# A change to a kernel

A Trainium2 kernel in Tile for eight cores. Each change is traced through the code before it is run; then its result is given, and at the end why.

## The inputs

From the reference program:

~~~python
D_MODEL = 1024
BATCH = 1
SEQ = 512
DEPTH = 1
MOBA_HEADS = 8
MOBA_HEAD_DIM = 64
MOBA_BLOCK = 256
MOBA_TOPK = 3
MOBA_QCHUNK = 64
SWA_Q_HEADS = 8
SWA_KV_HEADS = 2
SWA_HEAD_DIM = 64
SWA_WINDOW = 128
SWA_BLOCK = 128
MEM_HEADS = 4
MEM_HEAD_DIM = 128
MEM_LEN = 256
NUM_BUCKETS = 32
MAX_EXACT = NUM_BUCKETS // 2
REL_MAX_DISTANCE = 128
N_SELF_HEADS = MOBA_HEADS + SWA_Q_HEADS
FFN_HIDDEN = 2816
CONV_WIDTH = 3
RMS_EPS = 1e-6
MOBA_W = MOBA_HEADS * MOBA_HEAD_DIM
SWA_QW = SWA_Q_HEADS * SWA_HEAD_DIM
SWA_KVW = SWA_KV_HEADS * SWA_HEAD_DIM
MEM_W = MEM_HEADS * MEM_HEAD_DIM
IN_SPLITS = (MOBA_W, MOBA_W, MOBA_W, SWA_QW, SWA_KVW, SWA_KVW, MEM_W, D_MODEL, D_MODEL, D_MODEL)
IN_WIDTH = 3 * MOBA_W + SWA_QW + 2 * SWA_KVW + MEM_W + 3 * D_MODEL
kernel_name = "hybrid_moba_swa_mem_convffn"
_drawn_inputs = setup_float32
def setup_float32(seed: int = 0) -> dict:
    key = jax.random.key(0)
    ks = jax.random.split(key, 20)
    L, D, F = DEPTH, D_MODEL, FFN_HIDDEN
    return {
        "x": _normal(ks[0], (BATCH, SEQ, D), 1.0),
        "mem": _normal(ks[1], (BATCH, MEM_LEN, D), 1.0),
        "norm_mix_pre": 1.0 + _normal(ks[2], (L, D), 0.05),
        "norm_mix_post": 1.0 + _normal(ks[3], (L, D), 0.05),
        "norm_ffn_pre": 1.0 + _normal(ks[4], (L, D), 0.05),
        "norm_ffn_post": 1.0 + _normal(ks[5], (L, D), 0.05),
        "norm_mem": 1.0 + _normal(ks[6], (L, D), 0.05),
        "w_in": _normal(ks[7], (L, D, IN_WIDTH), D ** -0.5),
        "rel_bias": _normal(ks[8], (NUM_BUCKETS, N_SELF_HEADS), 0.3),
        "swa_sinks": _normal(ks[9], (L, SWA_Q_HEADS), 1.0),
        "w_mem_kv": _normal(ks[10], (L, D, 2 * MEM_W), D ** -0.5),
        "w_branch_moba": _normal(ks[11], (L, MOBA_W, D), MOBA_W ** -0.5),
        "w_branch_swa": _normal(ks[12], (L, SWA_QW, D), SWA_QW ** -0.5),
        "w_branch_mem": _normal(ks[13], (L, MEM_W, D), MEM_W ** -0.5),
        "w_out": _normal(ks[14], (L, D, D), D ** -0.5),
        "w_ffn_up": _normal(ks[15], (L, D, 2 * F), D ** -0.5),
        "ffn_conv_w": _normal(ks[16], (L, CONV_WIDTH, 2 * F), CONV_WIDTH ** -0.5),
        "ffn_conv_b": _normal(ks[17], (L, 2 * F), 0.02),
        "w_ffn_down": _normal(ks[18], (L, F, D), F ** -0.5),
    }
def setup_float32(seed=0):
    import zlib
    import numpy as np
    out = dict(_drawn_inputs(seed))
    spreads = {}
    factors = {'ffn_conv_b': 3.461}
    for name, (base, spread) in spreads.items():
        noise = np.random.default_rng([zlib.crc32(name.encode()), seed]).standard_normal(out[name].shape)
        drawn = base * np.exp(spread * noise) if base else spread * noise
        out[name] = __import__('jax').numpy.asarray(drawn.astype(out[name].dtype))
    for name, factor in factors.items():
        out[name] = (out[name] * factor).astype(out[name].dtype)
    return out
def setup_inputs():
    return {k: jnp.asarray(v).astype(jnp.bfloat16) for k, v in setup_float32(0).items()}
~~~

## The kernel

This version passes the check below.

~~~python
import math
import ml_dtypes
import numpy as np
import concourse.bass as bass
from concourse import mybir
BF = mybir.dt.bfloat16
F32 = mybir.dt.float32
ACTF = mybir.ActivationFunctionType
ALU = mybir.AluOpType
AX = mybir.AxisListType
MASK = -1.0e30
EPS = 1e-6
def input_shard_spec():
    return {"x": (None, ("core_a", "core_b", "hbm"), None), "mem": (None, ("core_a", "core_b", "hbm"), None)}
def _bucket(n):
    n = max(n, 0)
    if n < 16:
        return n
    v = np.float32(np.log(np.float32(n) / np.float32(16)).astype(np.float32)) / np.float32(math.log(8.0)) * np.float32(16)
    return min(16 + int(v), 31)
def _onehots():
    oh = np.zeros((33, 1024), np.float32)
    for m in range(640):
        d = 511 - m
        oh[_bucket(d) if d >= 0 else 32, m] = 1.0
    for m in range(384):
        d = 255 - m
        oh[_bucket(d) if 0 <= d < 128 else 32, 640 + m] = 1.0
    return oh.astype(ml_dtypes.bfloat16)
def kernel(tc, ins, outs):
    nc = tc.nc
    out = outs[0]
    RG = [list(range(8))]
    from contextlib import ExitStack
    with ExitStack() as es:
        pool = es.enter_context(tc.sbuf_pool(name="sb", bufs=1))
        wk = es.enter_context(tc.sbuf_pool(name="wk", bufs=2))
        pmm = es.enter_context(tc.psum_pool(name="pmm", bufs=4))
        ptp = es.enter_context(tc.psum_pool(name="ptp", bufs=2))
        pac = es.enter_context(tc.psum_pool(name="pac", bufs=2))
        dpool = es.enter_context(tc.tile_pool(name="dr", bufs=1, space=bass.MemoryType.DRAM))
        sy = nc.sync
        eye = np.eye(128, dtype=np.float32)
        ident_d = nc.inline_tensor(np.concatenate([eye, eye[::-1]], 1).astype(ml_dtypes.bfloat16), name="ident_c")
        oh_d = nc.inline_tensor(_onehots(), name="onehot_c")
        win = ins["w_in"][0]
        def wslice(src, off, n):
            return src[:, bass.ds(off, n)].rearrange("(k p) c -> p k c", p=128)
        def gate(load, dep):
            tc.add_manual_dep(load.ins, dep.ins.name, mybir.DependencyInfo(mybir.DependencyClass.Sync, mybir.DependencyReason.DATA), reason="load order")
            return load
        class Ordered:
            def __init__(self, eng):
                self.eng = eng
            def __getattr__(self, name):
                f = getattr(self.eng, name)
                def call(*a, **k):
                    return tc.keep_in_program_order(f(*a, **k))
                return call
        te, ve, ac_ = Ordered(nc.tensor), nc.vector, nc.scalar
        sa = nc.scalar
        xm = pool.tile([96, 1024], BF, name="xm")
        sy.dma_start(out=xm[0:64, :], in_=ins["x"][0])
        sa.dma_start(out=xm[64:96, :], in_=ins["mem"][0])
        pid = sy.partition_id()
        ident = pool.tile([128, 256], BF, name="ident")
        sa.dma_start(out=ident[:], in_=ident_d[:, :])
        gr = pool.tile([40, 128], BF, name="gr")
        rb = pool.tile([33, 16], BF, name="rb")
        ve.memset(rb[:], MASK)
        epst = pool.tile([128, 1], F32, name="epst")
        ve.memset(epst[:], EPS)
        wz = pool.tile([128, 512], BF, name="wz")
        ve.memset(wz[:], 0.0)
        ones = pool.tile([128, 128], BF, name="ones")
        ve.memset(ones[:], 1.0)
        def preload(func, src):
            dm = wk.tile([128, 1], F32, name="dm", bufs=2)
            ac_.activation(dm[0:src.shape[0]], src, func, scale=0.0)
        preload(ACTF.Sqrt, epst[:])
        nc.gpsimd.dma_start(out=rb[0:32, :], in_=ins["rel_bias"][:, :])
        oh = pool.tile([33, 1024], BF, name="oh")
        nc.gpsimd.dma_start(out=oh[:], in_=oh_d[:, :])
        for i, nm in enumerate(["norm_mix_pre", "norm_mem"]):
            nc.gpsimd.dma_start(out=gr[8 * i:8 * i + 8, :], in_=ins[nm][0].rearrange("(k p) -> k p", p=128))
        def warm(lhsT, n):
            pw = pac.tile([128, 512], F32, name="acc")
            for _ in range(n):
                te.matmul(pw[0:lhsT.shape[1]], lhsT, wz[:], start=True, stop=True)
        warm(wz[:, 0:128], 7)
        jrev = ident[:, 128:256]
        ident = ident[:, 0:128]
        kvh = pid // 4
        mh = pid // 2
        wA = pool.tile([128, 8, 128], BF, name="wA")
        wB = pool.tile([128, 8, 128], BF, name="wB")
        wV = pool.tile([128, 8, 128], BF, name="wV")
        sy.dma_start(out=wA[:, :, 0:64], in_=wslice(win, pid * 64, 64))
        sy.dma_start(out=wA[:, :, 64:128], in_=wslice(win, pid * 64 + 1536, 64))
        sy.dma_start(out=wB[:, :, 0:64], in_=wslice(win, pid * 64 + 512, 64))
        sy.dma_start(out=wB[:, :, 64:128], in_=wslice(win, kvh * 64 + 2048, 64))
        Tsw = pool.tile([128, 257], BF, name="Tsw")
        hTs = [pool.tile([128, 4, 512], BF, name=f"hT{i}") for i in range(2)]
        mT = pool.tile([128, 8, 256], BF, name="mT")
        bo = pool.tile([128, 9, 3, 64], BF, name="bo")
        sg = pool.tile([128, 24, 64], BF, name="sg")
        h2 = pool.tile([128, 8, 8, 64], BF, name="h2")
        ac = [pool.tile([128, 8, 64], BF, name=f"ac{j}") for j in range(3)]
        og = pool.tile([64, 2, 8, 512], BF, name="og")
        cc = es.enter_context(tc.collective(replica_groups=RG, shared_outs=[t[:] for t in (*hTs, mT, bo, sg, h2, og, *ac)], sems=13))
        sems = list(cc.sems)
        gc = pool.tile([128, 40], F32, name="gc")
        pg = ptp.tile([128, 128], BF, name="tp")
        te.transpose(pg[:, 0:16], gr[0:16], ident[0:16, 0:16])
        ve.tensor_copy(gc[:, 0:16], pg[:, 0:16])
        def gcol(i):
            return gc[:, 8 * i:8 * i + 8]
        U = pool.tile([16, 1024], BF, name="U")
        for c in range(2):
            pu = pmm.tile([128, 512], F32, name="mm")
            te.matmul(pu[0:16, :], rb[:], oh[:, 512 * c:512 * c + 512], start=True, stop=True)
            if c == 0:
                ac_.copy(U[:, 512 * c:512 * c + 512], pu[0:16, :])
            else:
                ve.tensor_copy(U[:, 512 * c:512 * c + 512], pu[0:16, :])
        ud = dpool.tile([16, 1024], BF, name="ud")
        sa.dma_start(out=ud[:], in_=U[:])
        Tmb = pool.tile([128, 512], BF, name="Tmb")
        ssa = pool.tile([96, 1], F32, name="ssa")
        ssb = pool.tile([96, 1], F32, name="ssb")
        junk = pool.tile([96, 1024], BF, name="junk")
        ac_.activation(junk[:, 0:512], xm[:, 0:512], ACTF.Square, accum_out=ssa[:])
        ve.scalar_tensor_tensor(junk[:, 512:1024], xm[:, 512:1024], 1.0, xm[:, 512:1024], op0=ALU.mult, op1=ALU.mult, accum_out=ssb[:])
        ve.tensor_tensor(ssa[:], ssa[:], ssb[:], op=ALU.add)
        ssr = pool.tile([96, 1], F32, name="ssr")
        ac_.activation(ssr[:], ssa[:], ACTF.Sqrt, bias=epst[0:96], scale=1.0 / 1024)
        ve.reciprocal(ssa[:], ssr[:])
        dg0 = pool.tile([96, 96], BF, name="dg0")
        ve.tensor_scalar(dg0[:], ident[0:96, 0:96], ssa[:], None, op0=ALU.mult)
        preload(ACTF.Exp, ssr[:])
        ho = pool.tile([128, 8, 64], BF, name="ho")
        mo = pool.tile([128, 8, 32], BF, name="mo")
        pts = []
        hos = []
        for i in range(2):
            ps = ptp.tile([128, 4, 96], F32, name="tp")
            pts.append(ps)
            for k in range(4):
                kk = 4 * i + k
                te.matmul(ps[:, k], xm[:, 128 * kk:128 * kk + 128], dg0[:], start=True, stop=True)
            hos.append(ve.tensor_tensor(ho[:, 4 * i:4 * i + 4], ps[:, :, 0:64], gcol(0)[:, 4 * i:4 * i + 4].unsqueeze(2).to_broadcast([128, 4, 64]), op=ALU.mult))
            n = cc.remote_dma_broadcast_einops(hTs[i][:], ho[:, 4 * i:4 * i + 4], remote_sem=sems[9 + i], repeat="R p k f -> S p k (R f)")
            cc.wait_inc(sems[9 + i], n, acquire=[hTs[i][:]])
        for i in range(2):
            mv = ve.tensor_tensor(mo[:, 4 * i:4 * i + 4], pts[i][:, :, 64:96], gcol(1)[:, 4 * i:4 * i + 4].unsqueeze(2).to_broadcast([128, 4, 32]), op=ALU.mult)
        n = cc.remote_dma_broadcast_einops(mT[:], mo[:], remote_sem=sems[11], repeat="R p k f -> S p k (R f)")
        cc.wait_inc(sems[11], n, acquire=[mT[:]])
        gate(sy.dma_start(out=wV[:, :, 0:64], in_=wslice(win, pid * 64 + 1024, 64)), hos[1])
        sy.dma_start(out=wV[:, :, 64:128], in_=wslice(win, kvh * 64 + 2176, 64))
        us = ud[bass.ds(pid + 8, 1), 640:896]
        sy.dma_start(out=Tsw[:, 0:256], in_=bass.AP(us.tensor, us.offset, [[1, 128], [1, 256]]))
        sy.dma_start(out=Tsw[:, 256:257], in_=ins["swa_sinks"][0:1, bass.ds(pid, 1)].to_broadcast([128, 1]))
        um = ud[bass.ds(pid, 1), 0:512]
        sy.dma_start(out=Tmb[:], in_=bass.AP(um.tensor, um.offset, [[1, 128], [1, 512]]))
        wG = pool.tile([128, 8, 384], BF, name="wG")
        gate(sy.dma_start(out=wG[:], in_=wslice(win, pid * 384 + 2816, 384)), mv)
        wQm = pool.tile([128, 8, 128], BF, name="wQm")
        sy.dma_start(out=wQm[:], in_=wslice(win, mh * 128 + 2304, 128))
        wKm = pool.tile([128, 8, 128], BF, name="wKm")
        sy.dma_start(out=wKm[:], in_=wslice(ins["w_mem_kv"][0], mh * 128, 128))
        wVm = pool.tile([128, 8, 64], BF, name="wVm")
        sy.dma_start(out=wVm[:], in_=wslice(ins["w_mem_kv"][0], pid * 64 + 512, 64))
        for i, nm in enumerate(["norm_mix_post", "norm_ffn_pre", "norm_ffn_post"]):
            sy.dma_start(out=gr[16 + 8 * i:24 + 8 * i, :], in_=ins[nm][0].rearrange("(k p) -> k p", p=128))
        cr = pool.tile([4, 2, 352], BF, name="cr")
        JW = [128, 128, 96]
        for hv in range(2):
            o = pid * 352 + hv * 2816
            sy.dma_start(out=cr[0:3, hv], in_=ins["ffn_conv_w"][0][:, bass.ds(o, 352)])
            sy.dma_start(out=cr[3:4, hv], in_=ins["ffn_conv_b"][0:1, bass.ds(o, 352)])
        wbr = pool.tile([128, 3, 4, 1024], BF, name="wbr", tag="wbr")
        wo = pool.tile([128, 8, 1024], BF, name="wo", tag="wo")
        wu = pool.tile([128, 8, 2, 352], BF, name="wu")
        wdr = ins["w_ffn_down"][0].rearrange("(r c) d -> r c d", c=352)
        wd = [None, None, None]
        def l_wbr(b, nm, dep):
            for h in range(2):
                gate(sy.dma_start(out=wbr[:, b, 2 * h:2 * h + 2], in_=ins[nm][0].rearrange("(k p) c -> p k c", p=128)[:, 2 * h:2 * h + 2]), dep)
        def l_wo(kk, dep):
            gate(sy.dma_start(out=wo[:, 2 * kk:2 * kk + 2], in_=ins["w_out"][0].rearrange("(k p) c -> p k c", p=128)[:, 2 * kk:2 * kk + 2]), dep)
        def l_wu(hv, dep):
            gate(sy.dma_start(out=wu[:, :, hv], in_=wslice(ins["w_ffn_up"][0], pid * 352 + hv * 2816, 352)), dep)
        def l_wd(j, tag, rhs, dep):
            if wd[j] is None:
                wd[j] = pool.tile([128, 8, 1024], BF, name=f"wd{j}", tag=tag)
            for rh in rhs:
                gate(sy.dma_start(out=wd[j][0:JW[j], 2 * rh:2 * rh + 2], in_=wdr[2 * rh:2 * rh + 2, 128 * j:128 * j + JW[j], :].rearrange("r p d -> p r d")), dep)
        warm(ho[:, 0:2].rearrange("p k f -> p (k f)"), 4)
        px = ptp.tile([128, 8, 64], BF, name="tp")
        for k in range(8):
            te.transpose(px[:, k], xm[0:64, 128 * k:128 * k + 128], ident[0:64, 0:64])
        xoT = pool.tile([128, 8, 64], BF, name="xoT")
        ve.tensor_copy(xoT[:], px[:])
        def hT(k):
            return hTs[k // 4][:, k % 4, :]
        def hTt(k, t):
            return hTs[k // 4][:, k % 4, 128 * t:128 * t + 128]
        qT = pool.tile([128, 512], BF, name="qT")
        kT = pool.tile([128, 512], BF, name="kT")
        vv = pool.tile([128, 4, 128], BF, name="vv")
        pq = pmm.tile([128, 512], F32, name="mm")
        pk = pmm.tile([128, 512], F32, name="mm")
        for kh in range(2):
            for p, w in ((pq, wA), (pk, wB)):
                for k in range(4 * kh, 4 * kh + 4):
                    te.matmul(p[:], w[:, k], hT(k), start=(k == 0), stop=(k == 7))
        ac_.mul(qT[:], pq[:], 0.125)
        ve.tensor_copy(kT[:], pk[:])
        pv = pmm.tile([128, 4, 128], F32, name="mm")
        for t in range(4):
            for k in range(8):
                te.matmul(pv[:, t], hTt(k, t), wV[:, k], start=(k == 0), stop=(k == 7))
        ac_.copy(vv[:], pv[:])
        oT = pool.tile([64, 8, 3, 64], BF, name="oT")
        qm = pool.tile([128, 512], BF, name="qm")
        km = pool.tile([128, 256], BF, name="km")
        vm = pool.tile([128, 2, 64], BF, name="vm")
        sgs = pool.tile([128, 3, 512], BF, name="sgs")
        def st_a(b, i):
            ps = pmm.tile([128, 512], F32, name="mm")
            extra, scale = 0, 1.0
            if b == 1:
                lo = max(0, i - 1)
                w = 128 * (i - lo + 1)
                extra = 1
                te.matmul(ps[:, 0:w + 1], jrev, Tsw[:, 256 - w:257], start=True, stop=False)
                te.matmul(ps[:, 0:w], qT[64:128, 128 * i:128 * i + 128], kT[64:128, 128 * lo:128 * i + 128], start=False, stop=True)
            elif b == 0:
                w = 128 * (i + 1)
                te.matmul(ps[:, 0:w], jrev, Tmb[:, 512 - w:512], start=True, stop=False)
                te.matmul(ps[:, 0:w], qT[0:64, 128 * i:128 * i + 128], kT[0:64, 0:w], start=False, stop=True)
            else:
                w = 256
                scale = 1.0 / math.sqrt(128.0)
                te.matmul(ps[:, 0:256], qm[:, 128 * i:128 * i + 128], km[:], start=True, stop=True)
            nm = wk.tile([128, 1], F32, name="nm", bufs=6)
            ve.tensor_reduce(nm[:], ps[:, 0:w + extra], axis=AX.X, op=ALU.max, negate=True)
            if scale != 1.0:
                ve.tensor_scalar(nm[:], nm[:], scale, None, op0=ALU.mult)
            rsum = wk.tile([128, 1], F32, name="rsum", bufs=6)
            P = wk.tile([128, 513], BF, name="P", bufs=4)
            ex = ac_.activation(P[:, 0:w + extra], ps[:, 0:w + extra], ACTF.Exp, bias=nm[:], scale=scale, accum_out=rsum[:])
            return [b, i, w // 128, P, rsum, None, ex]
        def st_b(st, ev):
            b, i, nb, P, rsum, _, _ = st
            rinv = wk.tile([128, 1], F32, name="rinv", bufs=3)
            ve.reciprocal(rinv[:], rsum[:])
            dg = wk.tile([128, 128], BF, name="dg", bufs=2)
            ve.tensor_scalar(dg[:], ident, rinv[:], None, op0=ALU.mult)
            pt = ptp.tile([128, 4, 128], F32, name="tp")
            for j in range(nb):
                te.matmul(pt[:, j], P[:, 128 * j:128 * j + 128], dg[:], start=True, stop=True)
            PT = wk.tile([128, 4, 128], BF, name="PT", bufs=4)
            if ev:
                ac_.copy(PT[:, 0:nb], pt[:, 0:nb])
            else:
                ve.tensor_copy(PT[:, 0:nb], pt[:, 0:nb])
            st[5] = PT
        pos = {}
        def st_c(st):
            b, i, nb, _, _, PT, _ = st
            if i == 0:
                pos[b] = pac.tile([64, 512], F32, name="acc")
            po = pos[b]
            for j in range(nb):
                if b == 1:
                    v = vv[:, max(0, i - 1) + j, 64:128]
                elif b == 0:
                    v = vv[:, j, 0:64]
                else:
                    v = vm[:, j]
                te.matmul(po[:, 128 * i:128 * i + 128], v, PT[:, j], start=(j == 0), stop=(j == nb - 1))
            if i == 3:
                held["ev"] = ve.tensor_scalar(oT[:, :, b, :], po[:].rearrange("p (s f) -> p s f", s=8), 0.5, None, op0=ALU.mult)
                src = oT[:, :, b, :]
                n = 0
                for p0, s0 in ((0, 1), (64, 0)):
                    n += cc.remote_dma_broadcast_einops(bo[p0:p0 + 64, s0:s0 + 8, b, :], src, remote_sem=sems[b], rearrange="R p S f -> S p R f")
                cc.wait_inc(sems[b], n, acquire=[bo[:, :, b, :]])
        held = {}
        def f_mq(h):
            if h == 0:
                held["mq"] = pmm.tile([128, 512], F32, name="mm")
            pq = held["mq"]
            for k in range(4 * h, 4 * h + 4):
                te.matmul(pq[:], wQm[:, k], hT(k), start=(k == 0), stop=(k == 7))
            if h == 1:
                ac_.copy(qm[:], pq[:])
        def f_mk():
            pk = pmm.tile([128, 256], F32, name="mm")
            for k in range(8):
                te.matmul(pk[:], wKm[:, k], mT[:, k], start=(k == 0), stop=(k == 7))
            ve.tensor_copy(km[:], pk[:])
        def f_mv():
            pv = pmm.tile([128, 2, 64], F32, name="mm")
            for t in range(2):
                for k in range(8):
                    te.matmul(pv[:, t], mT[:, k, 128 * t:128 * t + 128], wVm[:, k], start=(k == 0), stop=(k == 7))
            ve.tensor_copy(vm[:], pv[:])
        def f_gate(b, h):
            if h == 0:
                held["g"] = pmm.tile([128, 512], F32, name="mm")
            p = held["g"]
            for k in range(4 * h, 4 * h + 4):
                te.matmul(p[:], wG[:, k, 128 * b:128 * b + 128], hT(k), start=(k == 0), stop=(k == 7))
            if h == 1:
                ac_.activation(sgs[:, b], p[:], ACTF.Tanh, scale=0.5)
        def f_gsend():
            n = 0
            for b in range(3):
                n += cc.remote_dma_broadcast_einops(sg[:].rearrange("p (r b) f -> p r b f", b=3)[:, :, b, :], sgs[:, b].rearrange("p (s f) -> p s f", s=8), remote_sem=sems[3], rearrange="R p S f -> S p R f")
            cc.wait_inc(sems[3], n, acquire=[sg[:]])
        cw = pool.tile([128, 24], F32, name="cw")
        def f_small():
            pg2 = ptp.tile([128, 128], BF, name="tp")
            te.transpose(pg2[:, 0:40], gr[0:40], ident[0:40, 0:40])
            ve.tensor_copy(gc[:, 16:40], pg2[:, 16:40])
            pg3 = ptp.tile([128, 32], BF, name="tp")
            for hv in range(2):
                for j in range(3):
                    c0 = hv * 12 + j * 4
                    te.transpose(pg3[0:JW[j], c0:c0 + 4], cr[:, hv, 128 * j:128 * j + JW[j]], ident[0:4, 0:4])
            pg3v = pg3[:, 0:24].rearrange("p (h j c) -> p h j c", h=2, j=3)
            cwv = cw[:].rearrange("p (h j c) -> p h j c", h=2, j=3)
            ve.tensor_copy(cwv[:, :, 0:2], pg3v[:, :, 0:2])
            ve.tensor_copy(cwv[0:96, :, 2], pg3v[0:96, :, 2])
        tmp = {}
        def branch(b):
            p = pmm.tile([128, 8, 64], F32, name="mm")
            for d in range(8):
                for j in range(4):
                    te.matmul(p[:, d], wbr[:, b, j, 128 * d:128 * d + 128], bo[:, 2 * j + 1, b, :], start=(j == 0), stop=(j == 3))
            t = wk.tile([128, 8, 64], F32, name="mgt", tag="tf", bufs=6)
            ve.scalar_tensor_tensor(t[:], sg[:, 8 * b:8 * b + 8, :], 1.0, p[:], op0=ALU.add, op1=ALU.mult)
            tmp[b] = t
        blocks = [(b, i) for b in (1, 0, 2) for i in range(4)]
        fill = {0: lambda: f_gate(1, 0), 1: lambda: f_gate(1, 1), 2: lambda: f_gate(0, 0), 3: lambda: f_gate(0, 1), 4: lambda: f_mq(0), 5: lambda: f_mq(1),
                6: f_mk, 7: f_mv, 8: lambda: f_gate(2, 0), 9: lambda: f_gate(2, 1), 10: f_gsend, 11: f_small}
        ldl = {0: lambda d: l_wbr(1, "w_branch_swa", d), 1: lambda d: l_wbr(0, "w_branch_moba", d), 3: lambda d: l_wbr(2, "w_branch_mem", d),
               5: lambda d: l_wo(0, d), 6: lambda d: l_wo(1, d), 7: lambda d: l_wo(2, d), 8: lambda d: l_wo(3, d)}
        sts = []
        for s in range(len(blocks) + 3):
            if s < len(blocks):
                sts.append(st_a(*blocks[s]))
                if s in ldl:
                    ldl[s](sts[s][6])
            if s in fill:
                fill[s]()
            if 0 <= s - 2 < len(blocks):
                st_b(sts[s - 2], s % 2)
            if s - 2 == len(blocks) - 1:
                preload(ACTF.Sqrt, sts[-1][5][:, 0, 0:1])
            if s >= 3:
                st_c(sts[s - 3])
                if s == 10:
                    l_wu(0, held["ev"])
        l_wu(1, held["ev"])
        l_wd(0, "wd0", range(4), held["ev"])
        branch(1)
        branch(0)
        t01 = wk.tile([128, 8, 64], F32, name="mgt", tag="tf", bufs=6)
        ve.tensor_tensor(t01[:], tmp[1][:], tmp[0][:], op=ALU.add)
        mg = pool.tile([128, 8, 64], BF, name="mg")
        py = pac.tile([128, 8, 64], F32, name="acc")
        for h in range(2):
            p = pmm.tile([128, 4, 64], F32, name="mm")
            for d in range(4):
                for j in range(4):
                    bm = te.matmul(p[:, d], wbr[:, 2, j, 512 * h + 128 * d:512 * h + 128 * d + 128], bo[:, 2 * j + 1, 2, :], start=(j == 0), stop=(j == 3))
            t = wk.tile([128, 4, 64], F32, name="mgu", tag="tu", bufs=2)
            ve.scalar_tensor_tensor(t[:], sg[:, 16 + 4 * h:20 + 4 * h, :], 1.0, p[:], op0=ALU.add, op1=ALU.mult)
            mgi = ve.tensor_tensor(mg[:, 4 * h:4 * h + 4], t01[:, 4 * h:4 * h + 4], t[:], op=ALU.add)
        for h in range(2):
            for d in range(8):
                for k in range(4 * h, 4 * h + 4):
                    wom = te.matmul(py[:, d], wo[:, k, 128 * d:128 * d + 128], mg[:, k], start=(h == 0 and d == 0 and k == 0), stop=(h == 1 and d == 7 and k == 7), skip_group_check=True)
        def rms_bcast(src):
            sq = wk.tile([128, 8, 64], BF, name="sq")
            ac_.activation(sq[:], src, ACTF.Square)
            pn = ptp.tile([128, 64], F32, name="tp")
            for k in range(8):
                te.matmul(pn[:], ones[:], sq[:, k], start=(k == 0), stop=(k == 7))
            r = wk.tile([128, 64], F32, name="rb_")
            ac_.activation(r[:], pn[:], ACTF.Sqrt, bias=epst[:], scale=1.0 / 1024)
            held["r"] = r
            rb16 = wk.tile([128, 64], BF, name="rc_")
            with nc.allow_low_precision(reason="bf16 row scale"):
                ve.reciprocal(rb16[:], r[:])
            return rb16[:].unsqueeze(1).to_broadcast([128, 8, 64])
        def gb(i):
            return gcol(i).unsqueeze(2).to_broadcast([128, 8, 64])
        pgm = wk.tile([128, 8, 64], BF, name="pgm")
        x1 = pool.tile([128, 8, 64], BF, name="x1")
        r = rms_bcast(py[:])
        ve.tensor_tensor(pgm[:], py[:], gb(2), op=ALU.mult)
        ve.tensor_tensor(pgm[:], pgm[:], r, op=ALU.mult)
        x1i = ve.tensor_tensor(x1[:], pgm[:], xoT[:], op=ALU.add)
        r = rms_bcast(x1[:])
        preload(ACTF.Gelu_apprx_tanh, held["r"][:, 0:1])
        hg = wk.tile([128, 8, 64], BF, name="pgm")
        ve.tensor_tensor(hg[:], x1[:], gb(3), op=ALU.mult)
        h2o = pool.tile([128, 8, 64], BF, name="h2o")
        hi = ve.tensor_tensor(h2o[:], hg[:], r, op=ALU.mult)
        n = cc.remote_dma_broadcast_einops(h2[:].rearrange("p r k f -> p r (k f)"), h2o[:].rearrange("p k f -> p (k f)"), remote_sem=sems[4], repeat="R p f -> S p R f")
        cc.wait_inc(sems[4], n, acquire=[h2[:]])
        l_wd(1, "wo", range(4), hi)
        l_wd(2, "wbr", range(4), hi)
        warm(h2o[:, 0:2].rearrange("p k f -> p (k f)"), 10)
        x1T = pool.tile([64, 1024], BF, name="x1T")
        for j in range(3):
            w = JW[j]
            ts = []
            for hv in range(2):
                p = pmm.tile([128, 512], F32, name="mm")
                for k in range(8):
                    te.matmul(p[0:w], wu[:, k, hv, 128 * j:128 * j + w], h2[:, :, k, :], start=(k == 0), stop=(k == 7))
                c0 = hv * 12 + j * 4
                t = wk.tile([128, 512], F32, name="cv", tag="tf", bufs=6)
                ac_.activation(t[0:w], p[0:w], ACTF.Identity, bias=cw[0:w, c0 + 3:c0 + 4], scale=cw[0:w, c0 + 2:c0 + 3])
                ve.scalar_tensor_tensor(t[0:w, 1:512], p[0:w, 0:511], cw[0:w, c0 + 1:c0 + 2], t[0:w, 1:512], op0=ALU.mult, op1=ALU.add)
                ve.scalar_tensor_tensor(t[0:w, 2:512], p[0:w, 0:510], cw[0:w, c0:c0 + 1], t[0:w, 2:512], op0=ALU.mult, op1=ALU.add)
                ts.append(t)
            g = wk.tile([128, 512], F32, name="gl", tag="tf", bufs=6)
            ac_.activation(g[0:w], ts[0][0:w], ACTF.Gelu_apprx_tanh)
            a = wk.tile([128, 512], BF, name="aa")
            ve.tensor_tensor(a[0:w], g[0:w], ts[1][0:w], op=ALU.mult)
            n = cc.remote_dma_broadcast_einops(ac[j][0:w], a[0:w].rearrange("p (s f) -> p s f", s=8), remote_sem=sems[5 + j], rearrange="R p S f -> S p R f")
            cc.wait_inc(sems[5 + j], n, acquire=[ac[j][:]])
        preload(ACTF.Sqrt, g[0:96, 0:1])
        p2 = pac.tile([128, 8, 64], F32, name="acc")
        for j in range(3):
            w = JW[j]
            if j == 2:
                pf = ptp.tile([64, 8, 128], BF, name="tp")
                for k in range(8):
                    te.transpose(pf[:, k], x1[:, k], ident)
                ac_.copy(x1T[:], pf[:].rearrange("p k f -> p (k f)"))
            for d in range(8):
                for R in range(8):
                    te.matmul(p2[:, d], wd[j][0:w, R, 128 * d:128 * d + 128], ac[j][0:w, R], start=(j == 0 and R == 0 and d == 0), stop=(j == 2 and R == 7 and d == 7), skip_group_check=True)
        sq = wk.tile([128, 8, 64], BF, name="sq")
        ac_.activation(sq[:], p2[:], ACTF.Square)
        yg = wk.tile([128, 8, 64], BF, name="pgm")
        ve.tensor_tensor(yg[:], p2[:], gb(4), op=ALU.mult)
        pn = pac.tile([64, 1], F32, name="acc")
        for k in range(8):
            te.matmul(pn[:], sq[:, k], ones[:, 0:1], start=(k == 0), stop=(k == 7))
        rt = pool.tile([64, 1], F32, name="rt")
        ac_.activation(rt[:], pn[:], ACTF.Sqrt, bias=epst[0:64], scale=1.0 / 1024)
        ve.reciprocal(rt[:], rt[:])
        fo = pool.tile([64, 2, 512], BF, name="fo")
        for h in range(2):
            pf = ptp.tile([64, 4, 128], BF, name="tp")
            for k in range(4):
                te.transpose(pf[:, k], yg[:, 4 * h + k], ident)
            ve.scalar_tensor_tensor(fo[:, h], pf[:].rearrange("p k f -> p (k f)"), rt[:], x1T[:, 512 * h:512 * h + 512], op0=ALU.mult, op1=ALU.add)
            n = cc.remote_dma_broadcast_einops(og[:, h], fo[:, h], remote_sem=sems[8 if h == 0 else 12], repeat="R p f -> S p R f")
            cc.wait_inc(sems[8 if h == 0 else 12], n, acquire=[og[:, h]])
            sy.dma_start(out=out[0].rearrange("(r p) (h d) -> p h r d", p=64, h=2)[:, h], in_=og[:, h])
~~~

## The check

Each version is built for the chip and then run in the instruction-level simulator with its race detector on. The run must end, and the outputs must be finite and agree with the reference within bounds. A version can fail by a data race, a semaphore race, a deadlock, NaN or inf, wrong values, a read of memory that it has not written, or a refusal by the build. The simulator fills memory that was never written with NaN and refuses most reads of bytes that still belong to an earlier tile. Tile gives a tile its slot at its first write; tiles of one tag take their slots in the order in which the code first writes them, while other ready work may be reordered; a deadlock over slots is found when the kernel is built.

## Change 1, to the kernel above

~~~diff
--- before.py
+++ after.py
@@ -3,6 +3,7 @@
 import numpy as np
 import concourse.bass as bass
 from concourse import mybir
+from concourse.libnrt import TRN2_NUM_CORES_PER_NODE, PhysicalAddress, get_dma_mask_from_physical, logical_to_physical_core_id
 BF = mybir.dt.bfloat16
 F32 = mybir.dt.float32
 ACTF = mybir.ActivationFunctionType
@@ -78,16 +79,16 @@
             dm = wk.tile([128, 1], F32, name="dm", bufs=2)
             ac_.activation(dm[0:src.shape[0]], src, func, scale=0.0)
         preload(ACTF.Sqrt, epst[:])
+        for i, nm in enumerate(["norm_mix_pre", "norm_mem"]):
+            nc.gpsimd.dma_start(out=gr[8 * i:8 * i + 8, :], in_=ins[nm][0].rearrange("(k p) -> k p", p=128))
         nc.gpsimd.dma_start(out=rb[0:32, :], in_=ins["rel_bias"][:, :])
         oh = pool.tile([33, 1024], BF, name="oh")
         nc.gpsimd.dma_start(out=oh[:], in_=oh_d[:, :])
-        for i, nm in enumerate(["norm_mix_pre", "norm_mem"]):
-            nc.gpsimd.dma_start(out=gr[8 * i:8 * i + 8, :], in_=ins[nm][0].rearrange("(k p) -> k p", p=128))
         def warm(lhsT, n):
             pw = pac.tile([128, 512], F32, name="acc")
             for _ in range(n):
                 te.matmul(pw[0:lhsT.shape[1]], lhsT, wz[:], start=True, stop=True)
-        warm(wz[:, 0:128], 7)
+        warm(wz[:, 0:128], 9)
         jrev = ident[:, 128:256]
         ident = ident[:, 0:128]
         kvh = pid // 4
@@ -104,10 +105,10 @@
         mT = pool.tile([128, 8, 256], BF, name="mT")
         bo = pool.tile([128, 9, 3, 64], BF, name="bo")
         sg = pool.tile([128, 24, 64], BF, name="sg")
-        h2 = pool.tile([128, 8, 8, 64], BF, name="h2")
+        h2 = [pool.tile([128, 8, 4, 64], BF, name=f"h2{i}") for i in range(2)]
         ac = [pool.tile([128, 8, 64], BF, name=f"ac{j}") for j in range(3)]
         og = pool.tile([64, 2, 8, 512], BF, name="og")
-        cc = es.enter_context(tc.collective(replica_groups=RG, shared_outs=[t[:] for t in (*hTs, mT, bo, sg, h2, og, *ac)], sems=13))
+        cc = es.enter_context(tc.collective(replica_groups=RG, shared_outs=[t[:] for t in (*hTs, mT, bo, sg, *h2, og, *ac)], sems=14))
         sems = list(cc.sems)
         gc = pool.tile([128, 40], F32, name="gc")
         pg = ptp.tile([128, 128], BF, name="tp")
@@ -115,17 +116,6 @@
         ve.tensor_copy(gc[:, 0:16], pg[:, 0:16])
         def gcol(i):
             return gc[:, 8 * i:8 * i + 8]
-        U = pool.tile([16, 1024], BF, name="U")
-        for c in range(2):
-            pu = pmm.tile([128, 512], F32, name="mm")
-            te.matmul(pu[0:16, :], rb[:], oh[:, 512 * c:512 * c + 512], start=True, stop=True)
-            if c == 0:
-                ac_.copy(U[:, 512 * c:512 * c + 512], pu[0:16, :])
-            else:
-                ve.tensor_copy(U[:, 512 * c:512 * c + 512], pu[0:16, :])
-        ud = dpool.tile([16, 1024], BF, name="ud")
-        sa.dma_start(out=ud[:], in_=U[:])
-        Tmb = pool.tile([128, 512], BF, name="Tmb")
         ssa = pool.tile([96, 1], F32, name="ssa")
         ssb = pool.tile([96, 1], F32, name="ssb")
         junk = pool.tile([96, 1024], BF, name="junk")
@@ -155,6 +145,18 @@
             mv = ve.tensor_tensor(mo[:, 4 * i:4 * i + 4], pts[i][:, :, 64:96], gcol(1)[:, 4 * i:4 * i + 4].unsqueeze(2).to_broadcast([128, 4, 32]), op=ALU.mult)
         n = cc.remote_dma_broadcast_einops(mT[:], mo[:], remote_sem=sems[11], repeat="R p k f -> S p k (R f)")
         cc.wait_inc(sems[11], n, acquire=[mT[:]])
+        warm(wz[:, 0:128], 3)
+        U = pool.tile([16, 1024], BF, name="U")
+        for c in range(2):
+            pu = pmm.tile([128, 512], F32, name="mm")
+            te.matmul(pu[0:16, :], rb[:], oh[:, 512 * c:512 * c + 512], start=True, stop=True)
+            if c == 0:
+                ac_.copy(U[:, 512 * c:512 * c + 512], pu[0:16, :])
+            else:
+                ve.tensor_copy(U[:, 512 * c:512 * c + 512], pu[0:16, :])
+        ud = dpool.tile([16, 1024], BF, name="ud")
+        sa.dma_start(out=ud[:], in_=U[:])
+        Tmb = pool.tile([128, 512], BF, name="Tmb")
         gate(sy.dma_start(out=wV[:, :, 0:64], in_=wslice(win, pid * 64 + 1024, 64)), hos[1])
         sy.dma_start(out=wV[:, :, 64:128], in_=wslice(win, kvh * 64 + 2176, 64))
         us = ud[bass.ds(pid + 8, 1), 640:896]
@@ -195,7 +197,7 @@
                 wd[j] = pool.tile([128, 8, 1024], BF, name=f"wd{j}", tag=tag)
             for rh in rhs:
                 gate(sy.dma_start(out=wd[j][0:JW[j], 2 * rh:2 * rh + 2], in_=wdr[2 * rh:2 * rh + 2, 128 * j:128 * j + JW[j], :].rearrange("r p d -> p r d")), dep)
-        warm(ho[:, 0:2].rearrange("p k f -> p (k f)"), 4)
+        warm(wz[:, 0:128], 7)
         px = ptp.tile([128, 8, 64], BF, name="tp")
         for k in range(8):
             te.transpose(px[:, k], xm[0:64, 128 * k:128 * k + 128], ident[0:64, 0:64])
@@ -345,7 +347,7 @@
             tmp[b] = t
         blocks = [(b, i) for b in (1, 0, 2) for i in range(4)]
         fill = {0: lambda: f_gate(1, 0), 1: lambda: f_gate(1, 1), 2: lambda: f_gate(0, 0), 3: lambda: f_gate(0, 1), 4: lambda: f_mq(0), 5: lambda: f_mq(1),
-                6: f_mk, 7: f_mv, 8: lambda: f_gate(2, 0), 9: lambda: f_gate(2, 1), 10: f_gsend, 11: f_small}
+                6: f_mk, 7: f_mv, 8: lambda: f_gate(2, 0), 9: lambda: f_gate(2, 1), 10: f_gsend, 11: f_small, 12: lambda: branch(1)}
         ldl = {0: lambda d: l_wbr(1, "w_branch_swa", d), 1: lambda d: l_wbr(0, "w_branch_moba", d), 3: lambda d: l_wbr(2, "w_branch_mem", d),
                5: lambda d: l_wo(0, d), 6: lambda d: l_wo(1, d), 7: lambda d: l_wo(2, d), 8: lambda d: l_wo(3, d)}
         sts = []
@@ -366,8 +368,8 @@
                     l_wu(0, held["ev"])
         l_wu(1, held["ev"])
         l_wd(0, "wd0", range(4), held["ev"])
-        branch(1)
         branch(0)
+        warm(wz[:, 0:128], 3)
         t01 = wk.tile([128, 8, 64], F32, name="mgt", tag="tf", bufs=6)
         ve.tensor_tensor(t01[:], tmp[1][:], tmp[0][:], op=ALU.add)
         mg = pool.tile([128, 8, 64], BF, name="mg")
@@ -405,25 +407,30 @@
         ve.tensor_tensor(pgm[:], py[:], gb(2), op=ALU.mult)
         ve.tensor_tensor(pgm[:], pgm[:], r, op=ALU.mult)
         x1i = ve.tensor_tensor(x1[:], pgm[:], xoT[:], op=ALU.add)
+        warm(wz[:, 0:128], 7)
         r = rms_bcast(x1[:])
         preload(ACTF.Gelu_apprx_tanh, held["r"][:, 0:1])
         hg = wk.tile([128, 8, 64], BF, name="pgm")
         ve.tensor_tensor(hg[:], x1[:], gb(3), op=ALU.mult)
         h2o = pool.tile([128, 8, 64], BF, name="h2o")
-        hi = ve.tensor_tensor(h2o[:], hg[:], r, op=ALU.mult)
-        n = cc.remote_dma_broadcast_einops(h2[:].rearrange("p r k f -> p r (k f)"), h2o[:].rearrange("p k f -> p (k f)"), remote_sem=sems[4], repeat="R p f -> S p R f")
-        cc.wait_inc(sems[4], n, acquire=[h2[:]])
+        for i in range(2):
+            hi = ve.tensor_tensor(h2o[:, 4 * i:4 * i + 4], hg[:, 4 * i:4 * i + 4], r[:, 0:4], op=ALU.mult)
+            sm = sems[4 if i == 0 else 13]
+            n = cc.remote_dma_broadcast_einops(h2[i][:].rearrange("p r k f -> p r (k f)"), h2o[:, 4 * i:4 * i + 4].rearrange("p k f -> p (k f)"), remote_sem=sm, repeat="R p f -> S p R f")
+            cc.wait_inc(sm, n, acquire=[h2[i][:]])
         l_wd(1, "wo", range(4), hi)
         l_wd(2, "wbr", range(4), hi)
-        warm(h2o[:, 0:2].rearrange("p k f -> p (k f)"), 10)
+        warm(wz[:, 0:128], 12)
         x1T = pool.tile([64, 1024], BF, name="x1T")
         for j in range(3):
             w = JW[j]
             ts = []
+            pu = [pmm.tile([128, 512], F32, name="mm") for _ in range(2)]
+            for kh, hv in ([(0, 0), (0, 1), (1, 0), (1, 1)] if j == 0 else [(0, 0), (1, 0), (0, 1), (1, 1)]):
+                for k in range(4 * kh, 4 * kh + 4):
+                    te.matmul(pu[hv][0:w], wu[:, k, hv, 128 * j:128 * j + w], h2[kh][:, :, k - 4 * kh, :], start=(k == 0), stop=(k == 7))
             for hv in range(2):
-                p = pmm.tile([128, 512], F32, name="mm")
-                for k in range(8):
-                    te.matmul(p[0:w], wu[:, k, hv, 128 * j:128 * j + w], h2[:, :, k, :], start=(k == 0), stop=(k == 7))
+                p = pu[hv]
                 c0 = hv * 12 + j * 4
                 t = wk.tile([128, 512], F32, name="cv", tag="tf", bufs=6)
                 ac_.activation(t[0:w], p[0:w], ACTF.Identity, bias=cw[0:w, c0 + 3:c0 + 4], scale=cw[0:w, c0 + 2:c0 + 3])
@@ -464,6 +471,16 @@
             for k in range(4):
                 te.transpose(pf[:, k], yg[:, 4 * h + k], ident)
             ve.scalar_tensor_tensor(fo[:, h], pf[:].rearrange("p k f -> p (k f)"), rt[:], x1T[:, 512 * h:512 * h + 512], op0=ALU.mult, op1=ALU.add)
-            n = cc.remote_dma_broadcast_einops(og[:, h], fo[:, h], remote_sem=sems[8 if h == 0 else 12], repeat="R p f -> S p R f")
-            cc.wait_inc(sems[8 if h == 0 else 12], n, acquire=[og[:, h]])
+        for arm in tc.SwitchCoreId([mybir.EngineType.Pool], n=TRN2_NUM_CORES_PER_NODE):
+            rank = arm.logical % 8
+            dst = logical_to_physical_core_id(arm.logical - rank, arm.node_id_4, trn_type="TRN2")
+            pa = PhysicalAddress.from_phys(dst)
+            mask = get_dma_mask_from_physical(arm.pa.phys, dst)
+            for h in range(2):
+                cc.remote_dma(og[:, h, rank, :], fo[:, h], remote_sem=sems[8 if h == 0 else 12], pid=pa.pnc, routing_id=pa.rid, dma_engine_mask=mask)
+            if rank == 0:
+                for h in range(2):
+                    n = sum(bin(get_dma_mask_from_physical(logical_to_physical_core_id(arm.logical + q, arm.node_id_4, trn_type="TRN2"), dst)).count("1") for q in range(8))
+                    cc.wait_inc(sems[8 if h == 0 else 12], n, acquire=[og[:, h]])
+        for h in range(2):
             sy.dma_start(out=out[0].rearrange("(r p) (h d) -> p h r d", p=64, h=2)[:, h], in_=og[:, h])
~~~

### Trace

1. The diff, in order:
   - An import of four names from `concourse.libnrt`.
   - The two `gr` loads move ahead of `rb` and `oh` on the GpSimd queue.
   - Warm-ups go 7 to 9, and 4 to 7 with `wz` in place of `ho`. New ones of 3, 3 and 7 appear, and 10 becomes 12. All use tag `acc`, 2 slots.
   - `h2` becomes two tiles [128, 8, 4, 64]. `sems` goes 13 to 14.
   - The `U`/`ud`/`Tmb` block moves behind the `mT` broadcast, with tag `mm`.
   - `branch(1)` moves to fill slot 12.
   - The h2 broadcast becomes two halves, on sems 4 and 13.
   - The up-projection allocates two `mm` tiles and interleaves their matmuls.
   - The final broadcast of `fo` becomes per-core `cc.remote_dma` to one core. Both output DMAs move after the switch.

2. Does moving the `gr` loads leave a read before its write? The first reader is `te.transpose(pg[:, 0:16], gr[0:16], ...)`, later in the text. The loads write rows 0-7 and 8-15, exactly the 16 rows read. Rows 16-39 are still loaded from `sy` before `f_small`.

3. Moved `U` block: `rb`, `oh` and `U` keep their names. `ud` is written by `sa.dma_start(out=ud[:], in_=U[:])`, and the reads through `us` and `um` still come after it in the text. `Tmb` is created before its load. The two `pu` tiles take `mm` slots 1 and 2, `pq` and `pk` slots 3 and 4, and `pv` needs any one of these released, such as `pu` c=0. Its reader `ac_.copy` depends only on `rb` and `oh`, so the slot frees. `preload(ACTF.Exp, ...)` now precedes that copy. By the Trainium skill's page on ScalarE activation LUTs, copy is present in every table set.

4. Can an `acc` slot deadlock? In written order: warm 9, warm 3, warm 7, pos[1], pos[0], pos[2], warm 3, py, warm 7, warm 12, p2, pn.
   - pos[1] opens at s=3 and is evacuated at s=6. pos[0] spans s=7 to 10, and pos[2] s=11 to 14.
   - The later warm 3 and `py` need pos[0] and pos[2] gone. Both were evacuated by `held["ev"]` copies that wait for no later matmul.
   - Warm 7 takes the slot warm 3 released, as `py` may still be live. Warm 12 follows the second `rms_bcast` on the ordered tensor queue, whose input `x1` is derived from `pgm`, after the reads of `py`.
   - `p2` then uses a free slot, and `pn` takes the other after warm 12. No cycle appears.
   - `wz` is [128, 512] zeros set by memset, so `wz[:, 0:128]` is a legal stationary operand and each output is one 2 KiB bank.

5. Does `branch(1)` at s=12 read something not yet sent? Block (1,3) is index 3, so its `st_c` and `bo` broadcast run at s=6. `l_wbr(1, ...)` is issued at s=0, and `f_gsend` at s=10 sends `sg`. The wait lines `acquire=[bo[:, :, b, :]]` and `acquire=[sg[:]]` cover both. Every core sends before it needs anything from `branch(1)`, so no cross-core cycle forms. The `p` tile holds one `mm` slot until VectorE reads it, and three remain. `tf` holds tmp[1], tmp[0] and t01 in 6 slots.

6. h2 halves: for i=0 the source `h2o[:, 0:4]` is 256 columns, and the destination rearranges to `p r (k f)` = [128, 8, 256]. i=1 is the same. Is `r[:, 0:4]` wrong for i=1? `r` is `rb16[:].unsqueeze(1).to_broadcast([128, 8, 64])`, identical along k, so it serves both. Semaphore use: 0-2 `bo`, 3 `sg`, 4 and 13 `h2`, 5-7 `ac`, 8 and 12 `og`, 9-11 `hT`/`mT`. That is 14 distinct, with no sharing. h2 bytes per partition: 2 x 8 x 4 x 64 x 2 = 8192, as before.

7. Up-projection, j=0: order (0,0), (0,1), (1,0), (1,1). `pu[0]` gets k 0-3, then `pu[1]` k 0-3, then each its k 4-7. The starts clear separate banks, and the PSUM page of the Trainium skill limits that clearing to the written bank and quadrants, so the open sums survive. For j=1 and j=2 each hv completes with k=0..7. Indices `k - 4 * kh` run 0..3. With w = 96 at j=2, rows 0-95 only are written and read. Two tiles per j in four slots: j=2 reuses j=0's after the convolution reads.

8. The final exchange. Each core finds its arm: `rank = arm.logical % 8`, and `dst` comes from `arm.logical - rank`, the rank-0 core of the group. For ranks 0, 3 and 7 the written destinations are `og[:, h, 0, :]`, `og[:, h, 3, :]` and `og[:, h, 7, :]`, all on that one core. Shapes match: [64, 512] from `fo[:, h]`. Slices are disjoint. Rank 0 waits on sems 8 and 12 for the sum of the eight senders' mask bit counts. How one `remote_dma` increments per mask bit is not in the printed lines, so that count cannot be checked here.

9. What do the other seven cores read? The final loop stands outside the switch: `sy.dma_start(out=..., in_=og[:, h])` runs on every core. On rank 3, who writes local `og`? Before, `remote_dma_broadcast_einops(og[:, h], ..., repeat="R p f -> S p R f")` filled every core's `og`, and `cc.wait_inc(...)` ran on every core. Now rank 3's own sends land on rank 0, no core targets rank 3, and `wait_inc` stands under `if rank == 0`. `og` has no memset and no other writer. All 64 x 2 x 8 x 512 elements on ranks 1-7 are therefore never written.

10. Could something excuse the read? `og` has its own slot in pool `sb` with `bufs=1`, so no earlier tile's data lies there; it is unwritten memory, filled with NaN in the simulator. If only rank 0's output is compared and a plain DMA copy of unwritten bytes is tolerated, the read does no harm. Which cores' outputs are compared is not in the printed lines. The check names a read of unwritten memory as a failure without any such exception.

11. Rank 0's order: both halves are sent before either wait, and both waits come before its output DMAs, which read `og` acquired by those waits. On the GpSimd queue its own sends do not stand behind either of these waits.

12. Forecast. The slot orders, split h2, moved table block and semaphore set close in steps 2-7. The standing fault is step 9: on seven of eight cores the output DMA reads `og`, which nothing writes, on every schedule. It would surface as a never-written read, or as NaN in those cores' outputs. The doubt is whether the check looks at anything but the first core, since the single-destination gather only makes sense if the output is taken there.

Verdict before the run: it reads memory that it has not written, or goes out of bounds (chance of passing: 42 in 100).

### Result

The version read memory that it had not written, or went out of bounds.

~~~text
concourse.bass_interp.WorkerFailure: Worker process crashed during simulation: 2 (exit code 1), 3 (exit code 1), 4 (exit code 1), 5 (exit code 1), 6 (exit code 1), 7 (exit code 1)
Worker 2 raised RuntimeError: Attempt to read data for sbuf tensor og_162 (id: 29) accessed memory that's uninitialized
(The other workers' errors are in this exception's `raised`, and on stderr.)
~~~

## Trying a fix

Step 9 found this fault: `og_162`, which worker 2 reads uninitialized, is `og` in the final `sy.dma_start`. Workers 2 to 7 are receivers of nothing. The repair lets only rank 0, which gathers all eight rows, read `og`, on Pool, the switch's engine.

~~~diff
--- before.py
+++ after.py
@@ -483,4 +483,3 @@
                     n = sum(bin(get_dma_mask_from_physical(logical_to_physical_core_id(arm.logical + q, arm.node_id_4, trn_type="TRN2"), dst)).count("1") for q in range(8))
                     cc.wait_inc(sems[8 if h == 0 else 12], n, acquire=[og[:, h]])
-        for h in range(2):
-            sy.dma_start(out=out[0].rearrange("(r p) (h d) -> p h r d", p=64, h=2)[:, h], in_=og[:, h])
+                    nc.gpsimd.dma_start(out=out[0].rearrange("(r p) (h d) -> p h r d", p=64, h=2)[:, h], in_=og[:, h])
~~~

Only the arm with rank 0 now reads `og`, after the counts on sems 8 and 12, so no core reads rows that nobody sent. The main risk is that the check also wants `out` from the other seven cores, which no longer write it. The mask bit count, which the crash may have hidden, and a plain DMA inside an arm are smaller risks. The single-destination gather suggests that the first core's output is what counts. Chance of passing: 56 in 100.

The patched version passed the check.

The run confirms that the read of `og` on cores that receive nothing was the fault, that no second one stood behind it, and that the check does not need those seven cores to write `out`. The patched version was not run on a chip. The patch cures the fault. It keeps the gather and gives up the output DMAs on ranks 1 to 7 and the sync queue for those on rank 0.

## Why change 1 failed

The rule comes from the message: a DMA may not read SBUF bytes never written. The message names workers 2 to 7 and not worker 1. Worker 1 is rank 0, the receiver; by the code rank 7 receives nothing either, and nothing printed shows why it is not listed. Before the change, `repeat="R p f -> S p R f"` pushed every core's half to every core, so the output loop could run everywhere. `cc.wait_inc` protects nothing on ranks 1 to 7: it executes nothing itself, and the join pads the other arms to the largest count, so the wait passes there without data.

On a chip the failing version's output DMA on those cores would copy to `out` whatever bytes `og`'s slot held; whether that harms a result depends on whether `out` is shared or read there, which is not printed (not run).

The trace in hindsight. The forecast was right, and step 9 decided it. Recounted: 14 distinct semaphores, 8192 bytes per partition for the two `h2` tiles, and 256 columns per half all agree with the code. Step 8 rested on left-out lines, the increment per mask bit. Step 10's doubt whether the read might be tolerated is settled: the read itself ends the run, whichever cores' outputs are compared. The patched version keeps the sends and counts of step 8 unchanged and passes, so that doubt closes as well for the simulator.

To carry over. When a broadcast to all cores becomes a send to one core, check every later local read of the destination buffer on the other cores, and whether it is restricted to the receiver as the wait is.
